# A change to a kernel

A Trainium2 kernel in raw Bass. Each change is traced through the code before it is run; then its result is given, and at the end why.

## The inputs

From the reference program:

~~~python
D_MODEL = 1024
BATCH = 1
SEQ = 512
DEPTH = 2
DEC_BATCH = 8
DEC_SEQ = 1
PAST_LEN = 1024
PAGE_SIZE = 128
SB_HEADS = 8
SB_HEAD_DIM = 64
D_SB = SB_HEADS * SB_HEAD_DIM
Q_BLOCK = 128
SB_BIAS_INIT = -7.0
POOL_WINDOWS = (2, 4, 8, 16)
N_POOL_GROUPS = len(POOL_WINDOWS)
D_POOL = D_MODEL // 2
POOL_GD = D_POOL // N_POOL_GROUPS
POOL_HIST = max(POOL_WINDOWS) - 1
D_CONV = D_MODEL
CONV_WIDTH = 31
CONV_HIST = CONV_WIDTH - 1
N_EXPERT_GROUPS = 4
EXPERTS_PER_GROUP = 4
N_EXPERTS = N_EXPERT_GROUPS * EXPERTS_PER_GROUP
TOP_K_IN_GROUP = 2
D_EXPERT = D_MODEL // 2
D_PLE = 256
N_AB_LAYERS = (DEPTH + 1) // 2
N_C_LAYERS = DEPTH // 2
EPS = 1e-6
kernel_name = 'stickbreak_pool_conformer_hmoe_decoder_step'
~~~

The reference program's inputs, by name, type and shape:

~~~text
x_prompt: float32 [1, 512, 1024]
x_sample: float32 [8, 1, 1024]
p_prompt: float32 [2, 1, 512, 256]
p_sample: float32 [2, 8, 1, 256]
cache_k: float32 [1, 80, 128, 8, 64]
cache_v: float32 [1, 80, 128, 8, 64]
state_pool: float32 [1, 8, 15, 512]
state_conv: float32 [1, 8, 30, 1024]
page_table: int32 [8, 8]
norm_mix: float32 [2, 1024]
norm_ffn: float32 [2, 1024]
norm_final: float32 [1024]
w_in_ab: float32 [1, 1024, 2048]
sb_bias: float32 [1, 8]
w_pool: float32 [1, 4, 128, 128]
pool_scale: float32 [1, 512]
w_out_ab: float32 [1, 1024, 1024]
w_in_c: float32 [1, 1024, 2048]
w_dw: float32 [1, 31, 1024]
b_dw: float32 [1, 1024]
ln_g_c: float32 [1, 1024]
ln_b_c: float32 [1, 1024]
w_out_c: float32 [1, 1024, 1024]
w_rg: float32 [2, 1024, 4]
b_rg: float32 [2, 4]
w_re: float32 [2, 1024, 16]
b_re: float32 [2, 16]
w_gate_e: float32 [2, 16, 1024, 512]
w_up_e: float32 [2, 16, 1024, 512]
w_down_e: float32 [2, 16, 512, 1024]
w_ple: float32 [2, 256, 1024]
w_ple_gate: float32 [2, 1024, 1024]
b_ple_gate: float32 [2, 1024]
g_ple_gate: float32 [2, 1024]
~~~

## The kernel

This version passes the check below. Parts that the changes do not touch are left out, as marked.

~~~python
from contextlib import ExitStack
import concourse.bass as bass
from concourse import mybir
ALU = mybir.AluOpType
ACT = mybir.ActivationFunctionType
F32 = mybir.dt.float32
R32 = mybir.dt.float32r
I32 = mybir.dt.int32
AX = mybir.AxisListType.X
P = 128
D = 1024
KT = D // P
TP, TS = 512, 8
T = TP + TS
HALF = T // 2
RT, NRT = 104, 5
SBH, DH = 8, 64
PAGES, PAGE = 8, 128
KEYS = 8
PIECES = 4
SUB = PAGE // KEYS
N_PHYS = 80
DPOOL, PW = 512, (2, 4, 8, 16)
# ... lines 24 to 38 left out
PAD = 16
# ... lines 40 to 43 left out
MULT = 1.0 / D
G_MIX, G_FFN, G_FIN, B_DW, LN_G, LN_B, B_PG, G_PG, P_SC = 0, 16, 32, 40, 48, 56, 64, 80, 96
# ... lines 46 to 61 left out
UNITS, FIRST_EXPERT = unit_plan()
UNIT = {u: n for n, u in enumerate(UNITS)}
# ... lines 64 to 72 left out
def dense_plan():
    order = [("x", i, "dve") for i in range(5)] + [("params", 0, "dve")]
    def norm(i):
        order.append(("norm", i, "act"))
    def moe(layer):
        order.append(("logits", layer, "dve"))
        order.extend(("rows", (layer, i), "act") for i in range(NRT))
        order.append(("rank", layer, "dve"))
        order.append(("table", layer, "dve"))
        order.extend(("combine", (layer, d), "dve") for d in range(KT))
    def ple(layer):
        order.extend(("pT", (layer, i), "act") for i in range(2))
        for m in range(KT):
            order.append(("pgate", (layer, m), "act"))
# ... lines 87 to 94 stand in the diff
    moe(0)
    norm(2)
    ple(0)
    norm(3)
    order += [("chist", i, "dve") for i in range(2)]
    for m in range(KT):
        order += [("cg", m, "act"), ("ca", m, "dve")]
    order += [("crow", 0, "act"), ("csrow", 0, "act")]
    order += [("conv", m, "act") for m in range(CONV_DVE, KT)]
    order += [("mean", 0, "act"), ("var", 0, "act")]
    order += [("woutc", m, "dve") for m in range(KT)]
# ... lines 106 to 112 left out
    for n, (name, i, engine) in enumerate(order):
# ... lines 114 to 116 left out
JOBS = dense_plan()
BY_NUMBER = sorted(JOBS.values())
def decoder_step(nc, a, out):
    with ExitStack() as ctx:
        def sb(name, shape, dt=F32):
            return ctx.enter_context(nc.sbuf_tensor(name, shape, dt))
# ... lines 123 to 127 left out
        def sem(name):
            return ctx.enter_context(nc.semaphore(name))
# ... lines 130 to 132 left out
        ps = ctx.enter_context(nc.psum_tensor("ps", [P, 8, 512], F32))
        ps_flat = ps[:].rearrange("p a b -> p (a b)")
# ... lines 135 to 144 left out
        before = sb("before", [P, P])
# ... lines 146 to 150 left out
        one = sb("one", [P, 1])
        sbb = sb("sbb", [P, SBH])
# ... lines 153 to 161 left out
        after = sb("after", [P, P])
# ... lines 163 to 187 left out
        kT = ar(4, T)
        v_tok = ar(NRT, 512)
        up = ar(4, PAD + T)
# ... lines 191 to 194 left out
        k_tok = ar(NRT, 512)
# ... lines 196 to 199 left out
        qbc = ar(2, 512)
        zz = ar(TS, KEYS, SBH)
        zl = ar(TS, KEYS, SBH)
        zr = qbc.rearrange("p a (b f h) -> p (a b) f h", b=TS, f=KEYS)[:, 0:TS]
# ... lines 204 to 264 left out
        s_kused = sem("s_kused")
        s_filled = sem("s_filled")
        s_drained = {"act": sem("s_drained_act"), "dve": sem("s_drained_dve")}
# ... lines 268 to 278 left out
        s_qbc = [sem(f"s_qbc{i}") for i in range(2)]
        s_kq = sem("s_kq")
        s_hist, s_upz, s_cuz = sem("s_hist"), sem("s_upz"), sem("s_cuz")
        s_kout, s_vout = sem("s_kout"), sem("s_vout")
        s_cs, s_turned, s_own = sem("s_cs"), sem("s_turned"), sem("s_own")
        s_zf, s_zs, s_ab, s_ln = sem("s_zf"), sem("s_zs"), sem("s_ab"), sem("s_ln")
        s_sp, s_spm, s_cf, s_dd = sem("s_sp"), sem("s_spm"), sem("s_cf"), sem("s_dd")
        s_we, s_wm, s_pv, s_ot = sem("s_we"), sem("s_wm"), sem("s_pv"), sem("s_ot")
        s_zv, s_za, s_zw, s_vo = sem("s_zv"), sem("s_za"), sem("s_zw"), sem("s_vo")
# ... lines 288 to 314 left out
        def unit(n):
            return slots[SLOT[n]][0][:]
# ... lines 317 to 324 left out
        def drain_wait(eng, name, i):
            n = JOBS[(name, i)][0]
            eng.wait_ge(s_filled, n + 1)
            return slot(n)
# ... lines 329 to 333 left out
        def unit_wait(eng, n):
            if is_cache(UNITS[n]):
                eng.wait_ge(s_cland[SLOT[n]], 16 * landed_count(n))
            else:
                eng.wait_ge(s_wland[SLOT[n]], 16 * landed_count(n))
        def h_wait(eng, upd, k):
            if upd == "x":
                eng.wait_ge(s_drained["dve"], JOBS[("x", 4)][2])
            elif upd[:3] == "ple":
                eng.wait_ge(s_h, 8 * int(upd[3]) + k + 1)
            else:
                job = ("combine", (int(upd[3]), k)) if upd[:3] == "moe" else (upd, k)
                eng.wait_ge(s_drained["dve"], JOBS[job][2])
# ... lines 347 to 352 left out
        def used_wait(eng, n):
            u = UNITS[n]
            if u[0] == "k":
                eng.wait_ge(s_kused, u[1] + 1)
# ... lines 357 to 360 left out
            else:
# ... lines 362 to 365 left out
                eng.wait_ge(s_filled, JOBS[last][0] + 1)
# ... lines 367 to 379 left out
        def _(sp):
            def free_wait(n):
                if unit_before(n) is not None:
                    used_wait(sp, unit_before(n))
            def load(n):
# ... lines 385 to 387 left out
                sp.dma_start(dst, src).then_inc(s_wland[SLOT[n]], 16)
            x_src = a["x_prompt"][0].rearrange("(i p) d -> p i d", p=P)
            sp.dma_start(x_tok[:, :, 0:D // 2], x_src[:, :, 0:D // 2]).then_inc(s_in, 16)
            sp.dma_start(x_tok[:, :, D // 2:D], x_src[:, :, D // 2:D]).then_inc(s_rest, 16)
            sp.dma_start(x_smp, a["x_sample"][:, 0, :]).then_inc(s_rest, 16)
            for g in range(PAGES):
                sp.dma_start(page_of[SUB * g:SUB * g + SUB, :], a["page_table"][:, g].partition_broadcast(SUB),
                             allow_slow_non_contiguous=True).then_inc(s_pt, 16)
            load(0)
# ... lines 397 to 403 stand in the diff
            sp.dma_start(out["pool_sample"][0, :, HIST - 1, :], q_row[:, 1, :]).then_inc(s_kout, 16)
            sp.wait_ge(s_drained["dve"], JOBS[("urow", 0)][2])
            sp.dma_start(out["pool_prompt"][0, 0], u_row).then_inc(s_kout, 16)
            sp.wait_ge(s_drained["act"], JOBS[("v", 2)][2])
            sp.dma_start(out["v_prompt"][0, 0].rearrange("(i p) h d -> p i (h d)", p=P), v_tok[:, 0:4, :]).then_inc(s_vout, 16)
            sp.dma_start(out["v_sample"][0, :, 0].rearrange("b h d -> b (h d)"), v_tok[0:TS, 4, :]).then_inc(s_vout, 16)
            load(UNIT[("w_out_ab", 0)])
            load(UNIT[("w_out_ab", 1)])
            for layer in range(2):
# ... lines 413 to 422 left out
                def expert_load(n, w, e):
                    sp.dma_start(*expert_part(w, e, n % RING)).then_inc(s_wland[SLOT[n]], 16)
# ... lines 425 to 429 left out
                def load_step_in_loop(e0, e):
                    n = u0 + 3 * e0 - 1
                    for i, (w, x, kind) in enumerate(((gate, e, "gate"), (upw, e, "up"), (down, e - 1, "down"))):
                        sp.wait_ge(s_hused, half_units(kind, layer, x - 2))
# ... lines 434 to 445 left out
                sp.wait_ge(s_tab, 2 * layer + 2)
                more = sp.value_load(flag[0:1, 0:1], min_val=0, max_val=1)
                with sp.If(more > 0):
                    with sp.Fori(0, EXTRA) as n:
                        column = sp.value_load(extra[0:1, 0, bass.ds(n, 1)], min_val=0, max_val=NE * BLK - 1)
                        with sp.If(column > 0):
                            e = sp.value_load(extra[0:1, 1, bass.ds(n, 1)], min_val=0, max_val=NE - 1)
                            sp.wait_ge(ov[layer]["eused"], n + 1)
                            for s, w in enumerate((gate, upw, down)):
                                sp.dma_start(*expert_part(w, e, s)).then_inc(ov[layer]["land"], 16)
                            sp.wait_ge(ov[layer]["eused"], n + 2)
                            sp.sem_inc(ov[layer]["spdone"], 1)
# ... lines 458 to 460 left out
        def _(pool):
# ... lines 462 to 469 left out
            def link(ins):
                steps[0] += 1
                ins.then_inc(s_pool, 1)
                pool.wait_ge(s_pool, steps[0])
# ... lines 474 to 490 left out
            def load_cache(kind, b):
                n = UNIT[(kind, b)]
                if unit_before(n) is not None:
                    used_wait(pool, unit_before(n))
                pool.indirect_dma_start(unit(n), None, cache[kind],
                                        bass.IndirectOffsetOnAxis(ap=cache_row[:, b:b + 1], axis=0),
                                        bounds_check=last_cache_row, oob_is_err=False).then_inc(s_cland[SLOT[n]], 16)
            pool.wait_ge(s_rows, 1)
            load_cache("k", 0)
            load_cache("k", 1)
            stored(pool.dma_start(out["pool_sample"][0, :, 0:HIST - 1, :], a["state_pool"][0, :, 1:HIST, :]))
            stored(pool.dma_start(out["conv_sample"][0, :, 0:CHIST - 1, :], a["state_conv"][0, :, 1:CHIST, :]))
            pool.wait_ge(s_filled, JOBS[("params", 0)][0] + 1)
            pool.memset(up[:, :, 0:PAD], 0.0).then_inc(s_upz, 1)
            pool.dma_start(hist_rows, a["state_pool"][0].rearrange("b r c -> (b r) c")).then_inc(s_hist, 16)
# ... lines 506 to 538 stand in the diff
                    ins = pool.affine_select(out=buf[:, at:at + P], in_=buf[:, at:at + P], compare_op=ALU.is_gt,
                                             fill=0.0, base=0, pattern=[[1, P]], channel_multiplier=-1)
                return ins
            def mask_weights(h):
                pool.wait_ge(s_we, h + 1)
                mask(zs[:, h % 2, :]).then_inc(s_wm, 1)
            for h in range(SBH):
                if h:
# ... lines 547 to 554 stand in the diff
            for layer in range(2):
                routed = 2 * layer
                h_wait(pool, "wout" if layer == 0 else "woutc", KT - 1)
                pool.dma_start(wr[:, :, 0:NG], a["w_rg"][layer].rearrange("(k p) c -> p k c", p=P)).then_inc(s_rin, 16)
                pool.dma_start(wr[:, :, NG:20], a["w_re"][layer].rearrange("(k p) c -> p k c", p=P)).then_inc(s_rin, 16)
# ... lines 560 to 565 left out
                link(pool.iota(vals, [[T, 2], [RT, NRT]], base=1, channel_multiplier=1,
# ... lines 567 to 617 left out
                pool.wait_ge(s_filled, JOBS[("combine", (layer, KT - 1))][0] + 1)
                pool.dma_start(p_tok, a["p_prompt"][layer, 0].rearrange("(i p) c -> p i c", p=P)).then_inc(s_pin[0], 16)
                pool.dma_start(p_smp, a["p_sample"][layer, :, 0, :]).then_inc(s_pin[1], 16)
                if layer == 0:
# ... lines 622 to 626 left out
                    pool.wait_ge(s_drained["act"], JOBS[("csrow", 0)][2])
# ... lines 628 to 630 left out
            for i in range(5):
                pool.wait_ge(s_drained["act"], JOBS[("y", i)][2])
# ... lines 633 to 639 left out
        def _(act):
            steps = [0]
            def link(ins):
                steps[0] += 1
                ins.then_inc(s_act, 1)
                act.wait_ge(s_act, steps[0])
# ... lines 646 to 651 left out
            act.dma_start(sbb[:], a["sb_bias"][0].partition_broadcast(P)).then_inc(s_in2, 16)
            act.dma_start(wpool[:], a["w_pool"][0].rearrange("g c d -> c g d")).then_inc(s_in2, 16)
            def copy_out(name, i, dst, src_of):
                s = drain_wait(act, name, i)
                nc.scalar.activation(dst, src_of(s), ACT.Copy).then_inc(s_drained["act"], 1)
            def halves(s):
                return s[:, :, 0:HALF]
            def square(q, k, src):
                if k >= 2:
                    act.wait_ge(s_sqadd, 8 * q + k - 1)
                nc.scalar.activation(sq[:, k % 2, 0:T], src[:, k, :], ACT.Square).then_inc(s_sq, 1)
            def norm(i, upd, squared=0):
# ... lines 664 to 666 left out
                s = drain_wait(act, "norm", i)
                nc.scalar.activation(rms[:].rearrange("p (a b) -> p a b", a=2), halves(s), ACT.Sqrt,
                                     bias=eps[:], scale=MULT).then_inc(s_drained["act"], 1)
            act.wait_ge(s_const, 1)
            norm(0, "x")
            two = lambda t: t.rearrange("p (a b) -> p a b", a=2)
# ... lines 673 to 687 stand in the diff
            def weights(h):
                act.wait_ge(s_dd, h + 1)
                nc.scalar.activation(zs[:, h % 2, :], zs[:, h % 2, :], ACT.Exp).then_inc(s_we, 1)
            for h in range(SBH):
                zb, eb = zs[:, h % 2, :], ex[:, h % 2, :]
                act.wait_ge(s_zf, h + 1)
# ... lines 694 to 707 stand in the diff
            for layer in range(2):
                if layer:
                    norm(4, "woutc")
                for i in range(NRT):
                    s = drain_wait(act, "rows", (layer, i))
# ... lines 713 to 718 left out
                    act.wait_ge(s_drained["act"], JOBS[("rows", (layer, i))][2])
                    act.dma_start(x_rows[layer][i * RT:(i + 1) * RT, :], xr[:, par, :]).then_inc(s_xr[par], 16)
                for n in range(2):
                    act.wait_ge(s_ri, 2 * layer + n + 1)
                    v = rs[:, 0, :] if n == 0 else rs[:, 1, 0:NRT]
                    nc.scalar.activation(v, v, ACT.Exp).then_inc(s_ro, 1)
                u0 = FIRST_EXPERT[layer]
                def high_part(hu0, j, free=True):
# ... lines 727 to 732 left out
                    nc.scalar.activation(high[hu0 % 4], unit(n)[:, at:at + HU], ACT.Copy).then_inc(s_hi, 1)
# ... lines 734 to 743 left out
                def expert_step(e0, j, last=False, base=NE * layer):
# ... lines 745 to 750 left out
                    nc.scalar.activation(sil, ps[:, 0, :], ACT.Silu).then_inc(s_sil, 1)
# ... lines 752 to 763 left out
                act.wait_ge(s_filled, JOBS[("rows", (layer, NRT - 1))][0] + 1)
                high_part(0, 0, free=False)
                high_part(1, 0, free=False)
                act.wait_ge(s_filled, JOBS[("table", layer)][0] + 1)
# ... lines 768 to 783 left out
                with act.If(more > 0):
                    with act.Fori(0, EXTRA) as n:
                        column = act.value_load(extra[0:1, 0, bass.ds(n, 1)], min_val=0, max_val=NE * BLK - 1)
                        with act.If(column > 0):
# ... lines 788 to 791 left out
                            nc.scalar.activation(sil, ps[:, 0, :], ACT.Silu).then_inc(o["sil"], 1)
# ... lines 793 to 796 left out
                s = drain_wait(act, "pT", (layer, 0))
                nc.scalar.activation(pT[:, :, 0:TP], s, ACT.Copy).then_inc(s_drained["act"], 1)
                s = drain_wait(act, "pT", (layer, 1))
                nc.scalar.activation(pT[:, :, TP:T], s[:, 0, 0:16].rearrange("p (k c) -> p k c", k=2),
                                     ACT.Copy).then_inc(s_drained["act"], 1)
                for m in range(KT):
                    s = drain_wait(act, "pgate", (layer, m))
                    if 8 * layer + m >= 2:
                        act.wait_ge(s_sig, 8 * layer + m - 1)
                    nc.scalar.activation(two(sig[:, m % 2, :]), halves(s), ACT.Sigmoid,
                                         bias=prm[:, B_PG + 8 * layer + m:B_PG + 8 * layer + m + 1]
# ... lines 808 to 814 left out
                for m in range(KT):
                    s = drain_wait(act, "cg", m)
                    if m >= 2:
                        act.wait_ge(s_cu, m - 1)
                    nc.scalar.activation(two(csig[:, m % 2, :]), halves(s), ACT.Sigmoid).then_inc(s_drained["act"], 1)
# ... lines 820 to 822 left out
                for m in range(CONV_DVE, KT):
                    for c in range(CW):
                        if n >= 4:
                            act.wait_ge(s_dused, n - 3)
                        nc.scalar.activation(diag[:, n % 4, :], ident[:], ACT.Copy,
                                             scale=wdw[:, m, c:c + 1]).then_inc(s_diag, 1)
                        n += 1
                    s = drain_wait(act, "conv", m)
                    nc.scalar.activation(acc[:, m, 0:TP], s[:, 0, :], ACT.Identity,
                                         bias=prm[:, B_DW + m:B_DW + m + 1], scale=1.0).then_inc(s_drained["act"], 1)
                s = drain_wait(act, "mean", 0)
                nc.scalar.activation(two(rms[:]), halves(s), ACT.Copy, scale=MULT).then_inc(s_drained["act"], 1)
# ... lines 835 to 837 left out
                s = drain_wait(act, "var", 0)
                nc.scalar.activation(two(rms[:]), halves(s), ACT.Sqrt, bias=eps[:], scale=MULT).then_inc(s_drained["act"], 1)
                for k in range(KT):
                    act.wait_ge(s_lnx, k + 1)
                    nc.scalar.activation(xnT[:, k, :], acc[:, k, :], ACT.Silu, bias=prm[:, LN_B + k:LN_B + k + 1],
                                         scale=prm[:, LN_G + k:LN_G + k + 1]).then_inc(s_silu, 1)
# ... lines 844 to 850 left out
        def _(dve):
            steps = [0]
            v = nc.vector
            def link(ins):
                steps[0] += 1
                ins.then_inc(s_dve, 1)
                dve.wait_ge(s_dve, steps[0])
            def halves(s):
                return s[:, :, 0:HALF]
            def two(t):
                return t.rearrange("p (a b) -> p a b", a=2)
# ... lines 862 to 868 left out
            def norm(i, upd, gain, added=0):
                for k in range(added, KT):
                    add_square(i + (i > 3), k)
                dve.wait_ge(s_drained["act"], JOBS[("norm", i)][2])
                link(v.reciprocal(rstd[:], rms[:]))
                for k in range(KT):
                    h_wait(dve, upd, k)
                    v.scalar_tensor_tensor(xnT[:, k, :], hT[:, k, :], prm[:, gain + k:gain + k + 1], rstd[:],
                                           ALU.mult, ALU.mult).then_inc(s_xn, 1)
# ... lines 878 to 881 left out
            v.tensor_tensor(cache_row[:], cache_row[:], part_of[:].broadcast_to([P, TS]), ALU.add).then_inc(s_rows, 1)
            for i in range(4):
                s = drain_wait(dve, "x", i)
                v.tensor_copy(hT[:, 2 * i:2 * i + 2, 0:TP], s).then_inc(s_drained["dve"], 1)
            s = drain_wait(dve, "x", 4)
            v.tensor_copy(hT[:, :, TP:T], s[:, 0, 0:KT * TS].rearrange("p (k c) -> p k c", k=KT)
                          ).then_inc(s_drained["dve"], 1)
            s = drain_wait(dve, "params", 0)
# ... lines 890 to 893 left out
            for g, w in enumerate(PW):
                link(v.tensor_scalar(cfix[:, g, :], cfix[:, g, :], float(w), None, ALU.min))
            link(v.reciprocal(cfix[:], cfix[:]))
            for g, w in enumerate(PW):
                link(v.tensor_scalar(cfix[:, g, :], cfix[:, g, :], float(w), None, ALU.mult))
# ... lines 899 to 913 stand in the diff
                    dst = sq[:, level % 2, :]
                    at = 2 * width - 1
                    link(v.tensor_tensor(dst[:, at:528], src[:, at:528], src[:, at - width:528 - width], ALU.add))
                    src, width = dst, 2 * width
                link(v.tensor_tensor(src[:, PAD:PAD + 16], src[:, PAD:PAD + 16], cfix[:, g, :], ALU.mult))
                link(v.tensor_copy(hist[:, g, :, HIST], up[:, g, PAD + TP:PAD + T]))
                link(v.scalar_tensor_tensor(up[:, g, PAD:PAD + TP], src[:, PAD:PAD + TP], 1.0 / w,
                                            up[:, g, PAD:PAD + TP], ALU.mult, ALU.subtract))
# ... lines 922 to 975 stand in the diff
                zb, eb = zs[:, h % 2, :], ex[:, h % 2, :]
                dve.wait_ge(s_zs, h + 1)
                if h >= 2:
                    dve.wait_ge(s_cf, h - 1)
# ... lines 980 to 985 stand in the diff
                zb = zs[:, h % 2, :]
                dve.wait_ge(s_cf, h + 1)
                v.tensor_tensor(zb, zb, cstick, ALU.subtract).then_inc(s_dd, 1)
            def attend_out(p):
                dve.wait_ge(s_pv, 2 * p + 2)
                v.tensor_copy(xnT[:, p, 0:TP], ps[:, 6, :]).then_inc(s_ot, 1)
            def sample_out(b):
                dve.wait_ge(s_vused, b + 1)
                if b >= 2:
                    dve.wait_ge(s_turned, b - 1)
# ... lines 996 to 1006 stand in the diff
            own = ps_flat[:, 1280:1280 + 4 * TS * SBH].rearrange("p (j b h) -> p j b h", j=4, b=TS)
            for j in range(4):
                v.tensor_copy(xnT[0:64, j, TP:T], own[0:64, j, :, 2 * j])
                ins = v.tensor_copy(xnT[64:P, j, TP:T], own[64:P, j, :, 2 * j + 1])
            ins.then_inc(s_own, 1)
            for m in range(4):
                s = drain_wait(dve, "poolproj", m)
                v.tensor_scalar(two(xnT[:, 4 + m, :]), halves(s), prm[:, P_SC + m:P_SC + m + 1], None, ALU.mult
                                ).then_inc(s_drained["dve"], 1)
            def add_to_h(name, i, m):
                s = drain_wait(dve, name, i)
                v.tensor_tensor(two(hT[:, m, :]), two(hT[:, m, :]), halves(s), ALU.add).then_inc(s_drained["dve"], 1)
# ... lines 1019 to 1023 left out
            for layer in range(2):
# ... lines 1025 to 1029 left out
                s = drain_wait(dve, "logits", layer)
                v.tensor_tensor(lg, s[0:RT, 0, 0:100].rearrange("p (i c) -> p i c", c=20),
                                br.unsqueeze(1).broadcast_to([RT, NRT, 20]), ALU.add).then_inc(s_drained["dve"], 1)
                dve.wait_ge(s_drained["dve"], JOBS[("logits", layer)][2])
# ... lines 1034 to 1044 left out
                v.tensor_tensor(r20(0), gl, b4(r5(2)), ALU.subtract).then_inc(s_ri, 1)
# ... lines 1046 to 1053 left out
                v.tensor_tensor(rs[:, 1, 0:NRT], r5(10), r5(6), ALU.subtract).then_inc(s_ri, 1)
# ... lines 1055 to 1058 left out
                v.tensor_tensor(cnt, f16(m1), f16(m2), ALU.add).then_inc(s_cnt, 1)
                s = drain_wait(dve, "rank", layer)
# ... lines 1061 to 1068 left out
                dve.sem_inc(s_drained["dve"], 1)
# ... lines 1070 to 1088 left out
                s = drain_wait(dve, "table", layer)
# ... lines 1090 to 1097 left out
                dve.sem_inc(s_drained["dve"], 1)
                dve.sem_inc(s_tab, 1)
                u0 = FIRST_EXPERT[layer]
                def low_part(hu0, j):
# ... lines 1102 to 1105 left out
                    v.tensor_tensor(w_lo, w, high[hu0 % 4].bitcast(F32), ALU.subtract).then_inc(s_lo, 1)
                def turn_tokens(e, base=NE * layer):
                    dve.wait_ge(s_xt, base + e + 1)
                    v.tensor_tensor(xgT_lo, ps[:, 6:8, :].rearrange("p a (k c) -> p (a k) c", c=CAP),
                                    xgT_r.bitcast(F32), ALU.subtract).then_inc(s_xtl, 1)
                def hidden(e, base=NE * layer):
                    dve.wait_ge(s_hused, half_units("up", layer, e))
                    dve.wait_ge(s_sil, base + e + 1)
                    v.tensor_tensor(hid, sil, ps[:, 1, :], ALU.mult).then_inc(s_hid, 1)
                def expert_step(e0, j, last=False, base=NE * layer):
# ... lines 1116 to 1127 left out
                    v.tensor_tensor(hidT_lo, ps[:, 4, :].rearrange("p (k c) -> p k c", c=CAP),
                                    hidT_r.bitcast(F32), ALU.subtract).then_inc(s_htl, 1)
# ... lines 1130 to 1161 left out
                with dve.If(more > 0):
                    with dve.Fori(0, EXTRA) as n:
                        column = dve.value_load(extra[0:1, 0, bass.ds(n, 1)], min_val=0, max_val=NE * BLK - 1)
                        with dve.If(column > 0):
                            dve.wait_ge(o["sil"], n + 1)
                            v.tensor_tensor(hid, sil, ps[:, 1, :], ALU.mult).then_inc(o["hid"], 1)
# ... lines 1168 to 1170 left out
                for i in range(NRT):
                    dve.wait_ge(s_yg[i], 16 * (layer + 1))
                    link(v.tensor_scalar(yg[:, i, 0:D], yg[:, i, 0:D], wts[:, 0, i:i + 1], None, ALU.mult))
                    v.scalar_tensor_tensor(yg[:, i, 0:D], yg[:, i, D:2 * D], wts[:, 1, i:i + 1], yg[:, i, 0:D],
                                           ALU.mult, ALU.add).then_inc(s_yc, 1)
                for d in range(KT):
                    s = drain_wait(dve, "combine", (layer, d))
# ... lines 1178 to 1183 left out
                for m in range(KT):
                    s = drain_wait(dve, "pvalue", (layer, m))
                    dve.wait_ge(s_drained["act"], JOBS[("pgate", (layer, m))][2])
                    v.tensor_tensor(two(gv[:, m % 2, :]), two(sig[:, m % 2, :]), halves(s), ALU.mult
                                    ).then_inc(s_drained["dve"], 1)
                    dve.wait_ge(s_drained["dve"], JOBS[("pvalue", (layer, m))][2])
                    dve.sem_inc(s_sig, 1)
                    v.tensor_tensor(hT[:, m, :], hT[:, m, :], gv[:, m % 2, :], ALU.add).then_inc(s_h, 1)
# ... lines 1192 to 1196 left out
                for i in range(2):
                    s = drain_wait(dve, "chist", i)
# ... lines 1199 to 1213 left out
                for m in range(KT):
                    s = drain_wait(dve, "ca", m)
                    dve.wait_ge(s_drained["act"], JOBS[("cg", m)][2])
# ... lines 1217 to 1222 left out
                    dve.wait_ge(s_drained["dve"], JOBS[("ca", m)][2])
                    dve.sem_inc(s_cu, 1)
# ... lines 1225 to 1233 left out
                dve.sem_inc(s_acc, 1)
                dve.wait_ge(s_drained["act"], JOBS[("mean", 0)][2])
                for k in range(KT):
                    v.tensor_tensor(acc[:, k, :], acc[:, k, :], rms[:], ALU.subtract).then_inc(s_xc, 1)
# ... lines 1238 to 1240 left out
                dve.wait_ge(s_drained["act"], JOBS[("var", 0)][2])
                link(v.reciprocal(rstd[:], rms[:]))
                for k in range(KT):
                    v.tensor_tensor(acc[:, k, :], acc[:, k, :], rstd[:], ALU.mult).then_inc(s_lnx, 1)
# ... lines 1245 to 1250 left out
        def _(pe):
            mm = nc.tensor.matmul
# ... lines 1253 to 1295 left out
            def project(name, c, wait=None):
                n = UNIT[("w_in_ab", c)]
                unit_wait(pe, n)
# ... lines 1299 to 1302 left out
            pe.wait_ge(s_drained["act"], JOBS[("q", 3)][2])
            for m in range(4):
                ins = tr(s[0:TS, 0, m * P:(m + 1) * P], qT[:, m, TP:T], P)
            filled(ins)
            project("k", 1)
# ... lines 1308 to 1314 stand in the diff
                    for m in range(4):
                        ins = tr(s[0:rows, b, m * P:(m + 1) * P], kT[:, m, t * P:t * P + rows], P)
# ... lines 1317 to 1323 stand in the diff
            s = fill_wait(pe, "urow", 0)
            pe.wait_ge(s_hist, 16)
            for m in range(4):
                tr(s[0:HIST, 0, m * P:(m + 1) * P], up[:, m, PAD + TP - HIST:PAD + TP], P)
                ins = tr(s[:, 1, m * 120:(m + 1) * 120], hist_rows[:, m * P:(m + 1) * P], 120)
            filled(ins)
            n = UNIT[("w_in_ab", 2)]
            unit_wait(pe, n)
# ... lines 1332 to 1353 left out
            def sticks(h):
# ... lines 1355 to 1357 left out
                sp = ex[:, h % 2, :]
                for kb in range(4):
                    for src in range(kb, 4):
                        off = (src - kb) * P
                        width = TP - src * P
# ... lines 1363 to 1376 left out
            def sample_values(b):
                n = UNIT[("v", b)]
                unit_wait(pe, n)
                if b:
                    pe.wait_ge(s_vo, b)
                else:
                    pe.wait_ge(s_zw, 2)
                rows = unit(n).rearrange("p (f c) -> p f c", f=KEYS)
                for f in range(KEYS):
                    ins = mm(ps[0:SBH, 7, :], zz[:, b, f, :], rows[:, f, :], start=(f == 0), stop=(f == KEYS - 1))
                ins.then_inc(s_vused, 1)
            def turn_sample(b):
                pe.wait_ge(s_vo, b + 1)
                for j in range(4):
                    col = 1280 + (j * TS + b) * SBH
# ... lines 1392 to 1408 stand in the diff
            pe.wait_ge(s_zs, SBH)
            pe.wait_ge(s_own, 1)
            for m in range(4):
                channels("poolproj", m, wpool[:, m:m + 1, :], 1, src=up[:, m:m + 1, PAD:PAD + T])
            for c in range(2):
                n = UNIT[("w_out_ab", c)]
                unit_wait(pe, n)
                for m in range(4):
                    channels("wout", 4 * c + m, w_view(n)[:, :, m * P:(m + 1) * P], KT,
                             wait=(lambda k: pe.wait_ge(s_drained["dve"], JOBS[("poolproj", 3)][2]) if k == 4 else
                                   pe.wait_ge(s_own, 1)) if not c and not m else None)
            square_sums("norm", 1)
            for layer in range(2):
# ... lines 1422 to 1519 left out
                with pe.If(more > 0):
                    pe.wait_ge(s_y, NE * (layer + 1))
                    pe.wait_ge(s_hused, NHU * (layer + 1))
                    pe.sem_inc(o["eused"], 1)
# ... lines 1524 to 1668 left out
~~~

## The check

Each version is built for the chip and then run in the instruction-level simulator with its race detector on. The run must end, and the outputs must be finite and agree with the reference within bounds. A version can fail by a data race, a semaphore race, a deadlock, NaN or inf, wrong values, a read of memory that it has not written, or a refusal by the build. The simulator fills memory that was never written with NaN and refuses most reads of bytes that still belong to an earlier tile.

## Change 1, to the kernel above

~~~diff
--- before.py
+++ after.py
@@ -87,8 +87,8 @@
             order.append(("pvalue", (layer, m), "dve"))
     norm(0)
     order += [("q", m, "act") for m in range(4)] + [("qrow", 0, "act")]
-    order += [("k", m, "dve") for m in range(4)] + [("krow", i, "dve") for i in range(3)]
-    order += [("u", m, "dve") for m in range(4)] + [("srow", 0, "act"), ("urow", 0, "dve")]
+    order += [("k", m, "act") for m in range(4)] + [("krow", i, "act") for i in range(3)]
+    order += [("u", m, "act") for m in range(4)] + [("srow", 0, "act"), ("urow", 0, "dve")]
     order += [("v", i, "act") for i in range(3)]
     order += [("poolproj", m, "dve") for m in range(4)] + [("wout", m, "dve") for m in range(KT)]
     norm(1)
@@ -397,7 +397,7 @@
             sp.wait_ge(s_in2, 16 * 12)
             for n in range(1, 4):
                 load(n)
-            sp.wait_ge(s_drained["dve"], JOBS[("krow", 2)][2])
+            sp.wait_ge(s_drained["act"], JOBS[("krow", 2)][2])
             sp.dma_start(out["k_prompt"][0, 0].rearrange("(i p) h d -> p i (h d)", p=P), k_tok[:, 0:4, :]).then_inc(s_kout, 16)
             sp.dma_start(out["k_sample"][0, :, 0].rearrange("b h d -> b (h d)"), k_tok[0:TS, 4, :]).then_inc(s_kout, 16)
             sp.wait_ge(s_drained["act"], JOBS[("srow", 0)][2])
@@ -506,33 +506,23 @@
             load_cache("k", 2)
             def load_query(b):
                 if b >= 2:
-                    pool.wait_ge(s_kq, PIECES * (b - 1))
+                    pool.wait_ge(s_kq, b - 1)
                 pool.dma_start(qbc[:, b % 2, :], q_rows[b].partition_broadcast(P)).then_inc(s_qbc[b % 2], 16)
             pool.wait_ge(s_drained["act"], JOBS[("qrow", 0)][2])
             pool.dma_start(q_rows, q_row[:, 0, :]).then_inc(s_qrow, 16)
             pool.wait_ge(s_qrow, 16)
             load_query(0)
             load_query(1)
-            for b in range(TS):
-                n = UNIT[("k", b)]
-                unit_wait(pool, n)
-                pool.wait_ge(s_qbc[b % 2], 16 * (b // 2 + 1))
-                for piece in range(PIECES):
-                    width = KEYS // PIECES
-                    keys = unit(n).rearrange("p (f c) -> p f c", f=KEYS)[:, piece * width:(piece + 1) * width, :]
-                    pool.tensor_tensor(keys, keys, qbc[:, b % 2, :].unsqueeze(1).broadcast_to([P, width, 512]),
-                                       ALU.mult).then_inc(s_kq, 1)
-                if b + 2 < TS:
-                    load_query(b + 2)
-                if 1 <= b <= 5:
-                    load_cache("k", b + 2)
+            for b in range(6):
+                load_query(b + 2)
+                if b <= 4:
+                    load_cache("k", b + 3)
+                if b == 2:
+                    load_cache("v", 0)
                 if b == 4:
-                    load_cache("v", 0)
-                if b == 6:
                     load_cache("v", 1)
-                    load_cache("v", 3)
-            for b in (4, 5, 2):
-                load_cache("v", b)
+            load_cache("v", 3)
+            load_cache("v", 2)
             diag_at = (0, 512, 1024, 896)
             def mask(buf):
                 for n, at in enumerate(diag_at):
@@ -547,8 +537,10 @@
                     mask_weights(h - 1)
                 pool.wait_ge(s_sp, h + 1)
                 mask(ex[:, h % 2, :]).then_inc(s_spm, 1)
-                if h == 2 or h == 4:
-                    load_cache("v", 5 + h // 2)
+                if h < 2:
+                    load_cache("v", 4 + h)
+                if h == 3 or h == 4:
+                    load_cache("v", 3 + h)
             mask_weights(SBH - 1)
             pool.wait_ge(s_out, 16 * n_out[0])
             pool.wait_ge(s_vout, 32)
@@ -673,15 +665,19 @@
             for m in range(4):
                 copy_out("q", m, two(qT[:, m, :]), halves)
             copy_out("qrow", 0, q_row[:, 0, :], lambda s: s[0:TS, 0, :])
+            for m in range(4):
+                copy_out("k", m, two(kT[:, m, :]), halves)
+            for i in range(2):
+                copy_out("krow", i, k_tok[:, 2 * i:2 * i + 2, :], lambda s: s)
+            copy_out("krow", 2, k_tok[0:TS, 4, :], lambda s: s[0:TS, 0, :])
+            for m in range(4):
+                copy_out("u", m, two(up[:, m, PAD:PAD + T]), halves)
             copy_out("srow", 0, q_row[:, 1, :], lambda s: s[0:TS, 0, :])
             for i in range(2):
                 copy_out("v", i, v_tok[:, 2 * i:2 * i + 2, :], lambda s: s)
+            copy_out("v", 2, v_tok[0:TS, 4, :], lambda s: s[0:TS, 0, :])
             flat = lambda t: t.rearrange("p b g h -> p (b g h)")
             act.preload_act_table_set("natural_log_exp_and_others")
-            act.wait_ge(s_za, 1)
-            link(nc.scalar.activation(flat(zl), flat(zl), ACT.Exp))
-            nc.scalar.activation(flat(zl), flat(zl), ACT.Ln, bias=one[:], scale=1.0).then_inc(s_zw, 1)
-            copy_out("v", 2, v_tok[0:TS, 4, :], lambda s: s[0:TS, 0, :])
             act.wait_ge(s_pooled, 1)
             act.wait_ge(s_kout, 64)
             z = ps_flat[:, 0:1280]
@@ -694,14 +690,18 @@
                 if h >= 2:
                     act.wait_ge(s_pv, h - 1)
                 nc.scalar.activation(zb, z, ACT.Identity, bias=sbb[:, h:h + 1], scale=DH ** -0.5).then_inc(s_zs, 1)
-                if not h:
-                    act.wait_ge(s_za, 2)
-                    nc.scalar.activation(flat(zz), flat(zz), ACT.Exp).then_inc(s_zw, 1)
                 act.wait_ge(s_ab, h + 1)
                 link(nc.scalar.activation(eb, eb, ACT.Exp))
                 nc.scalar.activation(eb, eb, ACT.Ln, bias=one[:], scale=1.0).then_inc(s_ln, 1)
                 if h:
                     weights(h - 1)
+                if h == 0:
+                    act.wait_ge(s_za, 1)
+                    link(nc.scalar.activation(flat(zl), flat(zl), ACT.Exp))
+                    nc.scalar.activation(flat(zl), flat(zl), ACT.Ln, bias=one[:], scale=1.0).then_inc(s_zw, 1)
+                if h == 1:
+                    act.wait_ge(s_za, 2)
+                    nc.scalar.activation(flat(zz), flat(zz), ACT.Exp).then_inc(s_zw, 1)
             weights(SBH - 1)
             act.wait_ge(s_vout, 32)
             norm(1, "wout")
@@ -899,15 +899,14 @@
             norm(0, "x", G_MIX)
             def sum_keys(b):
                 n = UNIT[("k", b)]
-                dve.wait_ge(s_kq, PIECES * (b + 1))
+                unit_wait(dve, n)
+                dve.wait_ge(s_qbc[b % 2], 16 * (b // 2 + 1))
+                keys = unit(n).rearrange("p (f c) -> p f c", f=KEYS)
+                v.tensor_tensor(keys, keys, qbc[:, b % 2, :].unsqueeze(1).broadcast_to([P, KEYS, 512]),
+                                ALU.mult).then_inc(s_kq, 1)
+                dve.wait_ge(s_kq, b + 1)
                 v.tensor_reduce(zz[:, b, :, :].rearrange("p f h -> p (f h)"),
                                 unit(n).rearrange("p (f c) -> p f c", c=DH), AX, ALU.add).then_inc(s_kused, 1)
-            def drain_k(m):
-                s = drain_wait(dve, "k", m)
-                v.tensor_copy(two(kT[:, m, :]), halves(s)).then_inc(s_drained["dve"], 1)
-            def drain_u(m):
-                s = drain_wait(dve, "u", m)
-                v.tensor_copy(two(up[:, m, PAD:PAD + T]), halves(s)).then_inc(s_drained["dve"], 1)
             def pool_group(g, w):
                 src, width = up[:, g, :], 1
                 for level in range(g + 1):
@@ -922,54 +921,41 @@
                 link(v.tensor_reduce(rstd[:, 8 * g:8 * g + 8], hist[:, g, :, HIST + 1 - w:], AX, ALU.add))
                 link(v.scalar_tensor_tensor(up[:, g, PAD + TP:PAD + T], rstd[:, 8 * g:8 * g + 8], 1.0 / w,
                                             up[:, g, PAD + TP:PAD + T], ALU.mult, ALU.subtract))
-            drain_k(0)
-            drain_k(1)
-            drain_k(2)
-            sum_keys(0)
-            drain_k(3)
-            for i in range(3):
-                s = drain_wait(dve, "krow", i)
-                if i < 2:
-                    v.tensor_copy(k_tok[:, 2 * i:2 * i + 2, :], s).then_inc(s_drained["dve"], 1)
-                else:
-                    v.tensor_copy(k_tok[0:TS, 4, :], s[0:TS, 0, :]).then_inc(s_drained["dve"], 1)
-            sum_keys(1)
-            drain_u(0)
-            sum_keys(2)
-            drain_u(1)
-            drain_u(2)
-            sum_keys(3)
-            drain_u(3)
+            for b in range(5):
+                sum_keys(b)
             s = drain_wait(dve, "urow", 0)
             dve.wait_ge(s_upz, 1)
             v.tensor_copy(u_row, s[0:HIST, 0, :])
             v.tensor_copy(hist[:, :, :, 0:HIST], s[:, 1, 0:480].rearrange("p (g b r) -> p g b r", g=4, b=TS)
                           ).then_inc(s_drained["dve"], 1)
             dve.wait_ge(s_drained["dve"], JOBS[("urow", 0)][2])
-            pool_group(0, PW[0])
-            pool_group(1, PW[1])
-            sum_keys(4)
-            pool_group(2, PW[2])
-            pool_group(3, PW[3])
+            dve.wait_ge(s_drained["act"], JOBS[("u", 3)][2])
+            for g, w in enumerate(PW):
+                pool_group(g, w)
             dve.sem_inc(s_pooled, 1)
-            for b in range(5, TS):
-                sum_keys(b)
+            sum_keys(5)
+            sum_keys(6)
             flat = lambda t: t.rearrange("p b f h -> p (b f h)")
             by_head = lambda t: t.rearrange("p b f h -> p (b f) h")
-            dve.wait_ge(s_kused, TS)
-            link(v.scalar_tensor_tensor(by_head(zz), by_head(zz), DH ** -0.5,
-                                        sbb[:].unsqueeze(1).broadcast_to([P, TS * KEYS, SBH]), ALU.mult, ALU.add))
-            v.scalar_tensor_tensor(flat(zl), flat(zz), -1.0, flat(zz), ALU.mult, ALU.min).then_inc(s_za, 1)
-            dve.wait_ge(s_zw, 1)
-            link(v.scalar_tensor_tensor(flat(zl), flat(zz), 0.0, flat(zl), ALU.max, ALU.add))
-            link(v.tensor_copy(zr[:, :, KEYS - 1, :], zl[:, :, KEYS - 1, :]))
-            for f in range(KEYS - 2, -1, -1):
-                link(v.tensor_tensor(zr[:, :, f, :], zr[:, :, f + 1, :], zl[:, :, f, :], ALU.add))
-            dve.sem_inc(s_zv, 1)
-            link(v.tensor_tensor(flat(zz), flat(zz), flat(zr), ALU.subtract))
-            dve.wait_ge(s_cs, 1)
-            later = ps_flat[:, 2816:2816 + TS * SBH].rearrange("p (b h) -> p b h", b=TS)
-            v.tensor_tensor(zz, zz, later.unsqueeze(2).broadcast_to([P, TS, KEYS, SBH]), ALU.subtract).then_inc(s_za, 1)
+            def sample_logits():
+                sum_keys(SBH - 1)
+                dve.wait_ge(s_kused, TS)
+                link(v.scalar_tensor_tensor(by_head(zz), by_head(zz), DH ** -0.5,
+                                            sbb[:].unsqueeze(1).broadcast_to([P, TS * KEYS, SBH]), ALU.mult, ALU.add))
+                v.scalar_tensor_tensor(flat(zl), flat(zz), -1.0, flat(zz), ALU.mult, ALU.min).then_inc(s_za, 1)
+            def sample_sticks():
+                dve.wait_ge(s_zw, 1)
+                link(v.scalar_tensor_tensor(flat(zl), flat(zz), 0.0, flat(zl), ALU.max, ALU.add))
+                link(v.tensor_copy(zr[:, :, KEYS - 1, :], zl[:, :, KEYS - 1, :]))
+                for f in range(KEYS - 2, -1, -1):
+                    link(v.tensor_tensor(zr[:, :, f, :], zr[:, :, f + 1, :], zl[:, :, f, :], ALU.add))
+                dve.sem_inc(s_zv, 1)
+                link(v.tensor_tensor(flat(zz), flat(zz), flat(zr), ALU.subtract))
+            def sample_weights():
+                dve.wait_ge(s_cs, 1)
+                later = ps[:, 7, 0:TS * SBH].rearrange("p (b h) -> p b h", b=TS)
+                v.tensor_tensor(zz, zz, later.unsqueeze(2).broadcast_to([P, TS, KEYS, SBH]), ALU.subtract
+                                ).then_inc(s_za, 1)
             dve.wait_ge(s_kout, 64)
             cstick = ps_flat[:, 1536:1536 + 1280]
             def attend_front(h):
@@ -980,6 +966,10 @@
                 v.scalar_tensor_tensor(eb, zb, -1.0, zb, ALU.mult, ALU.min).then_inc(s_ab, 1)
                 if h:
                     attend_back(h - 1)
+                else:
+                    sample_logits()
+                if h >= 2:
+                    sample_out(h - 2)
                 dve.wait_ge(s_ln, h + 1)
                 v.scalar_tensor_tensor(eb, zb, 0.0, eb, ALU.max, ALU.add).then_inc(s_sp, 1)
             def attend_back(h):
@@ -996,11 +986,14 @@
                 v.tensor_copy(vo[:, b % 2, :], ps[0:SBH, 7, :]).then_inc(s_vo, 1)
             for h in range(SBH):
                 attend_front(h)
-                if h:
-                    sample_out(h - 1)
+                if h == 0:
+                    sample_sticks()
+                elif h == 1:
+                    sample_weights()
                 if h >= 3 and h % 2:
                     attend_out((h - 3) // 2)
             attend_back(SBH - 1)
+            sample_out(SBH - 2)
             sample_out(SBH - 1)
             attend_out(3)
             dve.wait_ge(s_turned, TS)
@@ -1308,7 +1301,7 @@
             for i in range(3):
                 s = fill_wait(pe, "krow", i)
                 if not i:
-                    pe.wait_ge(s_drained["dve"], JOBS[("k", 3)][2])
+                    pe.wait_ge(s_drained["act"], JOBS[("k", 3)][2])
                 for b in range(2 if i < 2 else 1):
                     t = 2 * i + b
                     rows = P if t < 4 else TS
@@ -1317,7 +1310,7 @@
                 filled(ins)
             project("u", 3)
             s = fill_wait(pe, "srow", 0)
-            pe.wait_ge(s_drained["dve"], JOBS[("u", 3)][2])
+            pe.wait_ge(s_drained["act"], JOBS[("u", 3)][2])
             for m in range(4):
                 ins = tr(s[0:TS, 0, m * P:(m + 1) * P], up[:, m, PAD + TP:PAD + T], P)
             filled(ins)
@@ -1392,17 +1385,23 @@
                     ins = tr(ps_flat[:, col:col + SBH], vo[:, b % 2, j * P:(j + 1) * P], SBH)
                 ins.then_inc(s_turned, 1)
             scores(0)
-            pe.wait_ge(s_zv, 1)
-            mm(ps_flat[:, 2816:2816 + TS * SBH], after[:], zr[:, :, 0, :], start=True, stop=True).then_inc(s_cs, 1)
             for h in range(SBH):
                 if h + 1 < SBH:
                     scores(h + 1)
+                if h >= 2:
+                    turn_sample(h - 2)
                 if h:
-                    turn_sample(h - 1)
                     values(h - 1)
                 sticks(h)
-                sample_values(h)
+                if h == 0:
+                    pe.wait_ge(s_zv, 1)
+                    mm(ps[:, 7, 0:TS * SBH], after[:], zr[:, :, 0, :], start=True, stop=True
+                       ).then_inc(s_cs, 1)
+                else:
+                    sample_values(h - 1)
+            sample_values(SBH - 1)
             values(SBH - 1)
+            turn_sample(SBH - 2)
             turn_sample(SBH - 1)
             pe.wait_ge(s_dd, SBH)
             pe.wait_ge(s_ot, 4)
~~~

### Trace

1. Hunks in order.
 - Plan: `k`, `krow`, `u` jobs move from "dve" to "act".
 - SP: the `krow` wait moves to `s_drained["act"]`.
 - Pool: the key products go; `s_kq` counts 1 per b; loads of k3..k7 and v0..v6 move.
 - Act: gains k, krow, u copies; `v` 2 moves earlier; the `zl` activations move inside the head loop, and the `zz` one from head 0 to head 1.
 - DVE: `sum_keys` now multiplies; drains leave; the sample work splits into `sample_logits`, `sample_sticks`, `sample_weights`; `later` moves from column 2816 (bank 5) to bank 7; `sample_out` lags by one more head.
 - PE: two waits move to act; the `s_cs` matmul goes to bank 7 after `sticks(0)`; `sample_values` and `turn_sample` shift by one head.

2. Does each engine drain in plan order? The act plan reads norm 0, q0..3, qrow, k0..3, krow0..2, u0..3, srow, v0..2, norm 1. The act code copies in exactly that order. DVE keeps x, params, urow, poolproj, wout. The counts in `JOBS[...][2]` come from `order`, so they follow. Printed waits on k 3, u 3 and krow 2 all name "act". Whether `scores` (1332 to 1353) holds such a wait is not printed.

3. `up` has a new writer. Act writes `up[:, m, PAD:PAD + T]`, while pool's memset covers `0:PAD`, which is disjoint. DVE waits for `s_upz`, the urow fill and then `s_drained["act"]` at `("u", 3)` before `pool_group`. The PE reads for srow and urow precede the urow fill, which DVE waits for before overwriting `up`. The Trainium skill's TensorE page says matmuls complete in program order, so the urow `filled` covers srow too.

4. `qbc` and `s_kq`. `load_query(2)` waits for 1, met by the product of b=0; `load_query(5)` waits for 4, the product of b=3; `load_query(7)` waits for 6, the product of b=5. Each is the previous reader of the same half. DVE waits for `16 * (b // 2 + 1)`: 16 for b=0, 48 for b=4, 64 for b=7. Each parity has at most one transfer in flight, so no other increment meets the wait.

5. In-place product on DVE. It reads `unit(n)` and `qbc`, both SBUF; `unit_wait(dve, n)` covers the landing. A same-engine read needs a semaphore by the VectorE page; `dve.wait_ge(s_kq, b + 1)` stands between product and reduce, and `dve.wait_ge(s_kused, TS)` before `zz` is read. DVE is the only incrementer of `s_kq`. Shapes are [128, 8, 512] on both sides.

6. Can the key loads starve DVE? DVE does b=0..4 before draining urow. k2 is issued before the queries, k3 at b=0, k4 at b=1, query 4 at b=2. All of these stand ahead of `load_cache("v", 0)`, so a blocked v0 does not stop `sum_keys(4)`. Query 5 and k6 come at b=3, query 6 and k7 at b=4, query 7 at b=5. The slot map (64 to 72) is left out. If v0 or v1 waits for an input weight, PE needs only act and urow drains, and DVE reaches urow after b=4. If k3..k7 follow earlier keys, `s_kused` supplies them.

7. v3 and v2 stand ahead of the first mask. Suppose one follows k7: its use comes from `sum_keys(SBH - 1)` in `attend_front(0)`, before DVE waits for `s_ln`, and needs nothing from the masks. No cycle there. The old order loaded v0..v5 before any mask, and its `sample_values(0)` stood behind `sticks(0)`, which needs a mask; hence v0..v5 cannot follow a v unit. v4 and v5, inside the loop, are therefore safe.

8. v6 at h=3 and v7 at h=4. When pool stops at h=3 after its mask, PE can finish `sticks(3)` and `sample_values(2)`. Formerly at h=2 it could finish `sample_values(2)`: the same reach. At h=4 the reach is `sample_values(3)`, formerly 4. Only v7 following v4 would stick; v7 after v4 is not shown by any printed line.

9. Heads 0 and 1. DVE: `s_ab` 1, logits, `s_za` 1, `s_ln` 1, `s_sp` 1, then `s_zw` 1. Act: Ln, `s_ln` 1, then `s_za` 1, giving `s_zw` 1. DVE then gives `s_zv`. PE: `scores(1)`, `sticks(0)`, `s_zv`, `s_cs`. At head 1 DVE takes `s_cf` 1 and gives `s_dd` 1 before waiting for `s_ln` 2. Act's `weights(0)` gets that `s_dd`, then waits for `s_za` 2, which DVE gives after `s_sp` 2 and `s_cs`. PE's `values(0)` needs `s_wm` 1, given by pool at h=1; then `sample_values(0)` gets `s_zw` 2. No circle.

10. A middle head, h=4. `attend_front(4)` does `attend_back(3)` (`s_cf` 4), then `sample_out(2)`: `s_vused` 3 comes from PE head 3, and `s_turned` 1 from PE head 2. PE head 4 does `turn_sample(2)` on `s_vo` 3, `values(3)`, `sticks(4)`, `sample_values(3)`, which waits for `s_vo` 3. All met.

11. Tail. PE head 7 ends with `sample_values(6)`; `sample_values(7)` waits for `s_vo` 7. DVE reaches `sample_out(6)` after `attend_out(2)` (`s_pv` 6, PE head 6) and `attend_back(7)` (`s_cf` 8). Then `s_vo` is 7, `s_vused` 8, and `sample_out(7)` needs `s_turned` 6 from head 7. The last two turns give `s_turned` 8; `attend_out(3)` gets `s_pv` 8.

12. Bank 7. Is the `later` matmul ordered after the dense drains? `s_zv` follows `s_zw` 1, which act gives after v 2, and DVE has drained urow. Is `later` read before `sample_values(0)` overwrites it? DVE's read gives `s_za` 2, act then gives `s_zw` 2, and PE waits for that. Each later matmul group waits for `s_vo` b. `start=True` covers the bits. One PSUM input on DVE is legal.

13. Bank 2 holds `z` up to 1280 and `own` from there. `turn_sample(h - 2)` now writes while act may read `z` of head h+1; can they meet? The PSUM page makes that a collision by bank and quadrant. `sample_out(h - 2)` directly precedes DVE's `s_ln` wait, while act still owes `weights(h - 1)`, a 1280-element Exp, before its next read. The four short transposes come first unless delayed. No semaphore says so, which leaves a small doubt; the columns themselves are disjoint.

14. `zr` shares bytes with `qbc`. `zr` is first written in `sample_sticks`, after the b=7 product was waited for through `s_kq` 8. PE's read of `zr` comes after `s_zv`. `zl` and `zr` live longer than before, into heads 0 and 1. They cannot share with the head 0 half of `zs`, since act formerly wrote head 0 while DVE still used them; whether `ex` shares with them is not printed, but its guard, `s_kout`, suggests `q_row` and `u_row`.

15. Weighing: every printed wait has its increment and no cycle appeared. The riskiest new access is the matmul into bank 7, closed by `pe.wait_ge(s_zw, 2)` and `pe.wait_ge(s_zv, 1)`. Residual risks are the unseen slot map (deadlock) and bank 2. The forecast is that the version passes.

Verdict before the run: it passes the check (chance of passing: 85 in 100).

### Result

The version passed the check. It also gave the right result on a Trainium2 chip.

## Why change 1 passed

A near version failed with a data race:

~~~text
PsumBankConflict: PSUM bank conflict (core 0): DVE READ(ps) and the earlier PE WRITE(ps) both use PSUM bank 5, partitions 0-31, and nothing orders them: the earlier instruction is PE instruction #338 and engine DVE is only synchronized with PE instructions through #337.
Prior Instruction I-4654 :  PE Matmult wait:S[s_zv]>=1 out=[dt.float32@ps_set+2816:[[4096, 128], [1, 64]]] in=[dt.float32@arena_set+13984:[[16100, 128], [64, 8], [1, 8]], dt.float32@after_set:[[128, 128], [1, 128]]] start_tensor_calc=True stop_tensor_calc=True tile_size=(128, 128) tile_position=(0, 0)  update:S[s_cs]++1
[cut]
~~~

From that version to this one:

~~~diff
--- before.py
+++ after.py
@@ -954,5 +954,5 @@
             def sample_weights():
                 dve.wait_ge(s_cs, 1)
-                later = ps_flat[:, 2816:2816 + TS * SBH].rearrange("p (b h) -> p b h", b=TS)
+                later = ps[:, 7, 0:TS * SBH].rearrange("p (b h) -> p b h", b=TS)
                 v.tensor_tensor(zz, zz, later.unsqueeze(2).broadcast_to([P, TS, KEYS, SBH]), ALU.subtract
                                 ).then_inc(s_za, 1)
@@ -969,4 +969,6 @@
                 else:
                     sample_logits()
+                if h >= 2:
+                    sample_out(h - 2)
                 dve.wait_ge(s_ln, h + 1)
                 v.scalar_tensor_tensor(eb, zb, 0.0, eb, ALU.max, ALU.add).then_inc(s_sp, 1)
@@ -989,6 +991,4 @@
                 elif h == 1:
                     sample_weights()
-                else:
-                    sample_out(h - 2)
                 if h >= 3 and h % 2:
                     attend_out((h - 3) // 2)
@@ -1389,4 +1389,6 @@
                 if h + 1 < SBH:
                     scores(h + 1)
+                if h >= 2:
+                    turn_sample(h - 2)
                 if h:
                     values(h - 1)
@@ -1394,10 +1396,8 @@
                 if h == 0:
                     pe.wait_ge(s_zv, 1)
-                    mm(ps_flat[:, 2816:2816 + TS * SBH], after[:], zr[:, :, 0, :], start=True, stop=True
+                    mm(ps[:, 7, 0:TS * SBH], after[:], zr[:, :, 0, :], start=True, stop=True
                        ).then_inc(s_cs, 1)
                 else:
                     sample_values(h - 1)
-                if h >= 2:
-                    turn_sample(h - 2)
             sample_values(SBH - 1)
             values(SBH - 1)
~~~

The weakest place is the matmul that writes `later`. This version issues it after `sticks(0)`; the old kernel issued it before the head loop. `cstick` covers columns 1536 to 2815, so its last 256 columns lie in bank 5 (2560 to 3071). The old place of `later`, 2816 to 2879, is in the same bank.

The near version kept column 2816 in the new position. `attend_back(0)` waits only for `s_cf` 1 and then reads `cstick`. The matmul, `#338`, is issued right after `sticks(0)` and may still be writing bank 5. The message fits: DVE is synchronized only through `#337`, and the write is at `ps_set+2816`. It names only `DVE READ(ps)`, but between giving `s_zv` and waiting for `s_cs` the only PSUM read that DVE makes is the one of `cstick` in `attend_back(0)`. The old kernel was protected by order: the matmul preceded `sticks(0)`, and DVE passed `dve.wait_ge(s_cs, 1)` before its head loop, so before any read of `cstick`.

Here `ps[:, 7, 0:TS * SBH]` moves it away from `cstick`. In bank 7, `dve.wait_ge(s_cs, 1)` puts the read after the matmul, and `pe.wait_ge(s_zw, 2)` puts `sample_values(0)` after that read, through `s_za` 2.

The deciding rule, that two engines need order by bank and not by column, stands in the message and in the Trainium skill's PSUM page.

The trace in hindsight. Step 12 decided it: it closes the reuse of bank 7 through `s_za` 2 and `s_zw` 2. It never asked why `later` had to leave bank 5, where `cstick` ends.

Step 13 is false in "No semaphore says so". Act's read of `z` for head h+1 follows `act.wait_ge(s_pv, h - 1)`, there `s_pv` h. That is `values(h - 1)`, which PE issues after `turn_sample(h - 2)`; matmuls complete in program order. The increment inside `values` is not printed, but `attend_out` fits one per head. The other lines that differ from the near version move `turn_sample(h - 2)` ahead of `values(h - 1)`, which makes this order in bank 2, and `sample_out(h - 2)` ahead of the `s_ln` wait; they are not part of the reported bank 5 fault.

Steps 6 to 8 rested on the left-out slot map, and step 14 on a guess about `ex`. The pass settles these for the simulator, and the chip run gave the right result.

To carry over. When a PSUM write moves past the increment another engine waits on, list everything that engine reads in the same bank, disjoint columns included, and check that its wait still covers the write.
